# A change to a kernel

A Trainium2 kernel in Tile for eight cores. Each change is traced through the code before it is run; then its result is given, and at the end why.

## The inputs

From the reference program:

~~~python
D_MODEL = 1024
BATCH = 1
SEQ = 1024
DEPTH = 1
N_META = 16
BLOCK = 128
META_PAD = BLOCK - N_META
RET_HEADS = 4
RET_DK = D_MODEL // 8
RET_DV = D_MODEL // 4
DIFF_HEADS = 8
DIFF_HD = D_MODEL // 16
DIFF_VD = 2 * DIFF_HD
CONV_WIDTH = D_MODEL
CONV_K = 3
N_BRANCH = 3
BRANCH_W = D_MODEL
D_FF = 4 * D_MODEL
EPS = 1e-6
NEG_INF = -1e30
IN_WIDTHS = (RET_HEADS * RET_DK, RET_HEADS * RET_DK, RET_HEADS * RET_DV, RET_HEADS * RET_DV,
             2 * DIFF_HEADS * DIFF_HD, 2 * DIFF_HEADS * DIFF_HD, DIFF_HEADS * DIFF_VD,
             CONV_WIDTH, CONV_WIDTH, CONV_WIDTH, N_BRANCH * D_MODEL)
D_IN = sum(IN_WIDTHS)
kernel_name = "hybrid_retention_diffattn_shortconv_block"
_drawn_inputs = setup_float32
def setup_float32(seed: int = 0) -> dict:
    key = jax.random.key(0)
    ks = jax.random.split(key, 13)
    nrm = jax.random.normal
    f32 = jnp.float32
    return {
        "x": nrm(ks[0], (BATCH, SEQ, D_MODEL), f32),
        "meta_tokens": nrm(ks[1], (N_META, D_MODEL), f32),
        "norm1_w": 1.0 + 0.02 * nrm(ks[2], (DEPTH, D_MODEL), f32),
        "w_in": nrm(ks[3], (DEPTH, D_MODEL, D_IN), f32) * D_MODEL ** -0.5,
        "conv_w": nrm(ks[4], (DEPTH, CONV_K, CONV_WIDTH), f32) * CONV_K ** -0.5,
        "diff_lambda": 0.1 * nrm(ks[5], (DEPTH, 4, DIFF_HD), f32),
        "diff_subln_w": 1.0 + 0.02 * nrm(ks[6], (DEPTH, DIFF_VD), f32),
        "w_branch": nrm(ks[7], (DEPTH, N_BRANCH, BRANCH_W, D_MODEL), f32) * BRANCH_W ** -0.5,
        "w_out": nrm(ks[8], (DEPTH, D_MODEL, D_MODEL), f32) * D_MODEL ** -0.5,
        "norm2_w": 1.0 + 0.02 * nrm(ks[9], (DEPTH, D_MODEL), f32),
        "w_up": nrm(ks[10], (DEPTH, D_MODEL, D_FF), f32) * D_MODEL ** -0.5,
        "w_down": nrm(ks[11], (DEPTH, D_FF, D_MODEL), f32) * D_FF ** -0.5,
        "final_norm_w": 1.0 + 0.02 * nrm(ks[12], (D_MODEL,), f32),
    }
def setup_float32(seed=0):
    import zlib
    import numpy as np
    out = dict(_drawn_inputs(seed))
    spreads = {}
    factors = {'diff_subln_w': 7.148, 'norm2_w': 3.545, 'final_norm_w': 2.875}
    for name, (base, spread) in spreads.items():
        noise = np.random.default_rng([zlib.crc32(name.encode()), seed]).standard_normal(out[name].shape)
        drawn = base * np.exp(spread * noise) if base else spread * noise
        out[name] = __import__('jax').numpy.asarray(drawn.astype(out[name].dtype))
    for name, factor in factors.items():
        out[name] = (out[name] * factor).astype(out[name].dtype)
    return out
def setup_inputs():
    return {k: jnp.asarray(v).astype(jnp.bfloat16) for k, v in setup_float32(0).items()}
~~~

## The kernel

This version passes the check below.

~~~python
import contextlib
import numpy as np
import ml_dtypes
import concourse.bass as bass
import concourse.tile as tile
from concourse import mybir
from concourse.libnrt import ArmIdentity, get_dma_mask_from_physical
BF = mybir.dt.bfloat16
F32 = mybir.dt.float32
ACT = mybir.ActivationFunctionType
ALU = mybir.AluOpType
AX = mybir.AxisListType
T = 1040
NM = 16
EPS = 1e-6
NB = 8
GRP = [list(range(8))]
def input_shard_spec():
    return {"conv_w": (None, None, ("core_a", "core_b", "hbm"))}
def _chip_peers():
    arms = [ArmIdentity(k, n=512) for k in range(512)]
    at = {(a.node_id_4, a.logical): a.pa for a in arms}
    return {int(a): [at[a.node_id_4, a.logical - a.logical % 8 + r] for r in range(8)] for a in arms}
def _consts():
    bf = ml_dtypes.bfloat16
    sq = np.zeros((128, 256), np.float32)
    sq[:, 0:128] = np.eye(128)
    q = np.arange(128)
    sq[:, 128:256] = np.where(q[:, None] >= q[None, :], 0.0, -1e30)
    pos = np.arange(T, dtype=np.float64)
    kaug = np.zeros((8, 2, T), np.float64)
    for h in range(8):
        slope = 2.0 ** (-(h + 1))
        kaug[h, 0] = slope * 32 * (pos // 32)
        kaug[h, 1] = slope * (pos % 32)
    ret = np.zeros((8, 128, 260), np.float32)
    i = np.arange(128, dtype=np.float64)
    for c in range(8):
        h = c // 2
        lg = np.log1p(-np.exp2(-5.0 - h))
        d = i[None, :] - i[:, None]
        ks = 128.0 ** -0.5
        ret[c, :, 0:128] = np.where(d >= 0, ks * np.exp(lg * np.maximum(d, 0)), 0.0)
        ret[c, :, 128:256] = np.exp(lg * (i + 1.0))[None, :]
        ret[c, :, 256] = ks * np.exp(lg * (127.0 - i))
        ret[c, :, 257] = np.exp(lg * 128.0)
        ret[c, 0:16, 258] = ks * np.exp(lg * (127.0 - np.arange(112, 128)))
    return sq.astype(bf), kaug.astype(bf), ret
def kernel(tc, ins, outs):
    nc = tc.nc
    out = outs[0]
    x = ins["x"]
    w_in = ins["w_in"]
    sq_np, kaug_np, ret_np = _consts()
    sq_d = nc.inline_tensor(sq_np, name="c_sq")
    kaug_d = nc.inline_tensor(kaug_np, name="c_kaug")
    ret_d = nc.inline_tensor(ret_np, name="c_ret")
    peers = _chip_peers()
    with tc.tile_pool(name="cst", bufs=1) as cst, \
         tc.tile_pool(name="xch", bufs=1) as xch, \
         tc.tile_pool(name="wst2", bufs=1) as wst2, \
         contextlib.ExitStack() as ctx:
        sq = cst.tile([128, 256], BF, name="sq")
        ident = sq[:, 0:128]
        mbias = sq[:, 128:256]
        rows = cst.tile([32, 128], BF, name="rows")
        colw = cst.tile([128, 32], F32, name="colw")
        mhalf = cst.tile([128, 1], F32, name="mhalf")
        ones = cst.tile([128, 128], BF, name="ones")
        gin = xch.tile([128, 8, 3, 128], BF, name="gin")
        din = xch.tile([128, 8, 128], BF, name="din")
        cin = xch.tile([128, 8, 128], BF, name="cin")
        rin = xch.tile([128, 8, 2, 128], BF, name="rin")
        qk = xch.tile([128, 2, T], BF, name="qk")
        def big():
            return wst2.tile([128, 8, 1024], BF, name="big", tag="big", bufs=6)
        nc.gpsimd.memset(mhalf[:], -0.5)
        nc.gpsimd.memset(ones[:], 1.0 / 256)
        def rstd_of(pool, ms, p, tag):
            r = pool.tile([128, 1], F32, name=tag, tag=tag, bufs=4)
            nc.gpsimd.tensor_tensor(r[0:p], ms, mhalf[0:p, 0:1], ALU.pow)
            return r
        with tc.tile_pool(name="sB", bufs=1, side="right") as sB, \
             tc.tile_pool(name="ps", bufs=1, space=bass.MemoryType.PSUM) as ps, \
             tc.collective(replica_groups=GRP, shared_outs=[gin[:], din[:], cin[:], rin[:], qk[:]], sems=5) as cc:
            sem_g, sem_d, sem_c, sem_r, sem_x = cc.sems
            poolA = tc.tile_pool(name="sA", bufs=1, side="left")
            s1 = poolA.__enter__()
            def proj_ps():
                return ps.tile([128, 512], F32, name="pj", tag="pj", bufs=2)
            def tr_ps(tag="trp"):
                return ps.tile([128, 1024], BF, name="trp", tag=tag, bufs=2)
            def xtile(name):
                return s1.tile([128, T], BF, name=name, tag="xt", bufs=4)
            def xtileB(name):
                return sB.tile([128, T], BF, name=name, tag="xtb", bufs=4)
            nc.scalar.dma_start(out=sq[:], in_=sq_d[:, :])
            xs = [s1.tile([128, 2, T], BF, name="xs", tag="S", bufs=2) for i in range(2)]
            xt = [xtile("xt")] + [xs[i // 2][:, i % 2, :] for i in range(4)] + [xtileB("xt") for t in range(4)]
            for t in (1, 2, 0, 3, 4):
                src = ins["meta_tokens"][:, :] if t == 0 else x[0, (t - 1) * 128:t * 128, :]
                nc.sync.dma_start(out=xt[t][0:(NM if t == 0 else 128), 0:1024], in_=src)
            nc.scalar.dma_start(out=rows[0:8, :], in_=ins["norm1_w"][0, :].rearrange("(k p) -> k p", p=128))
            nc.gpsimd.dma_start(out=rows[8:16, :], in_=ins["norm2_w"][0, :].rearrange("(k p) -> k p", p=128))
            nc.gpsimd.dma_start(out=rows[16:19, :], in_=ins["conv_w"][0, :, :])
            nc.gpsimd.dma_start(out=rows[19:20, :], in_=ins["diff_subln_w"][:, :])
            pid = nc.sync.partition_id()
            off = pid * 128
            hoff = (pid // 2) * 128
            wv = w_in[0].rearrange("(k p) n -> p k n", p=128)
            def wtile(pool, tag, bufs, *cols):
                w = pool.tile([128, 8, sum(c[2] for c in cols)], BF, name="w", tag=tag, bufs=bufs)
                at = 0
                for o, b, sz in cols:
                    nc.sync.dma_start(out=w[:, :, at:at + sz], in_=wv[:, :, bass.ds(o + b, sz)])
                    at += sz
                return w
            kq = [s1.tile([128, T], BF, name=f"kq{m}") for m in range(2)]
            qq = [s1.tile([128, 1024], BF, name=f"qq{m}") for m in range(2)]
            for m in range(2):
                nc.vector.memset(qq[m][64:66, :], 1.0)
            rc = s1.tile([128, 260], F32, name="rc")
            w_dq = wtile(s1, "A", 2, (off, 3072, 128))
            w_dk = wtile(s1, "A", 2, (off, 4096, 128))
            w_v = wtile(s1, "wv", 1, (off, 1024, 128), (off, 5120, 128))
            for t in range(5, 9):
                nc.sync.dma_start(out=xt[t][:, 0:1024], in_=x[0, (t - 1) * 128:t * 128, :])
            for m in range(2):
                nc.sync.dma_start(out=kq[m][64:66, :], in_=kaug_d[bass.ds(pid, 1), :, :].rearrange("a r t -> (a r) t"))
            lamt = s1.tile([128, 256], BF, name="lamt", tag="AT", bufs=2)
            nc.sync.dma_start(out=lamt[:], in_=ins["diff_lambda"][0].rearrange("a b -> (a b)").partition_broadcast(128))
            w_rx = wtile(sB, "wc", 2, (hoff + (pid % 2) * 512, 0, 128))
            nc.sync.dma_start(out=rc[:], in_=ret_d[bass.ds(pid, 1), :, :].rearrange("a p n -> (a p) n"))
            w_rg = wtile(sB, "wc", 2, (off, 2048, 128))
            wbr = {}
            def load_wbr(b):
                wbr[b] = big()
                nc.sync.dma_start(out=wbr[b][:], in_=ins["w_branch"][0, b].rearrange("(k p) n -> p k n", p=128))
            w_g = [wtile(sB, "xtb", 4, (pid * 384, 9216 + i * 128, 128)) for i in range(3)]
            w_cb = wtile(sB, "xtb", 4, (off, 6144, 128))
            load_wbr(1)
            load_wbr(0)
            w_cc = wtile(sB, "wc", 2, (off, 7168, 128))
            load_wbr(2)
            wout = big()
            nc.sync.dma_start(out=wout[:], in_=ins["w_out"][0].rearrange("(k p) n -> p k n", p=128))
            wupv = ins["w_up"][0].rearrange("(k p) n -> p k n", p=128)
            wdnv = ins["w_down"][0].rearrange("(k p) n -> p k n", p=128)
            wup = [big(), big()]
            nc.sync.dma_start(out=wup[0][:], in_=wupv[:, :, 0:1024])
            w_cx = wtile(sB, "wc", 2, (off, 8192, 128))
            nc.sync.dma_start(out=wup[1][:], in_=wupv[:, :, 1024:2048])
            META, H0, H1 = (0, NM), (NM, 512), (NM + 512, 512)
            def projT(w, chunks, evac, wo=0):
                for (c0, n) in chunks:
                    pt = proj_ps()
                    for k in range(8):
                        nc.tensor.matmul(pt[:, 0:n], lhsT=w[:, k, wo:wo + 128], rhs=hT[:, k, c0:c0 + n],
                                         start=(k == 0), stop=(k == 7))
                    with tc.high_priority():
                        evac(pt, c0, n)
            def ev_dq(pt, c0, n):
                nc.scalar.mul(qq[0][0:64, c0 - NM:c0 - NM + n], pt[0:64, 0:n], 0.125)
                nc.scalar.mul(qq[1][0:64, c0 - NM:c0 - NM + n], pt[64:128, 0:n], 0.125)
            def ev_dk(pt, c0, n):
                nc.vector.tensor_copy(kq[0][0:64, c0:c0 + n], pt[0:64, 0:n])
                nc.vector.tensor_copy(kq[1][0:64, c0:c0 + n], pt[64:128, 0:n])
            V = s1.tile([128, 9, 256], BF, name="V")
            def projV(t, eng):
                p = NM if t == 0 else 128
                c0 = 0 if t == 0 else NM + (t - 1) * 128
                pt = proj_ps()
                for k in range(8):
                    nc.tensor.matmul(pt[0:p, 0:256], lhsT=hT[:, k, c0:c0 + p], rhs=w_v[:, k, :], start=(k == 0), stop=(k == 7))
                if eng is nc.scalar:
                    nc.scalar.copy(V[0:p, t, :], pt[0:p, 0:256])
                else:
                    nc.vector.tensor_copy(V[0:p, t, :], pt[0:p, 0:256])
            qdT, kd = xtile("qdT"), xtile("kd")
            qT, kT = qk[:, 0, NM:T], qk[:, 1, :]
            intraT = rc[:, 0:128]
            qdec = rc[:, 128:256]
            rx = xtile("rx")
            def ev_rx(pt, c0, n):
                nc.scalar.copy(rx[:, c0:c0 + n], pt[:, 0:n])
            def exchange_qk():
                for arm in tc.SwitchCoreId([mybir.EngineType.Pool], n=512):
                    rank = arm.logical % 8
                    for to in (rank, rank ^ 1):
                        dst, me = peers[int(arm)][to], peers[int(arm)][rank]
                        mask = get_dma_mask_from_physical(me.phys, dst.phys)
                        assert mask.bit_count() == 16
                        cc.remote_dma(qk[:, rank % 2, :], rx[:], remote_sem=sem_x, pid=dst.pnc, routing_id=dst.rid, dma_engine_mask=mask)
                cc.wait_inc(sem_x, 32, acquire=[qk[:]])
            hT = sB.tile([128, 8, T], BF, name="hT")
            n1 = [colw[:, k:k + 1] for k in range(8)]
            cw = [colw[:, 16 + k:17 + k] for k in range(3)]
            sub_w = colw[:, 19:20]
            trb = {}
            def square(t, eng):
                p = NM if t == 0 else 128
                junk = s1.tile([128, T], BF, name="junk", tag="P", bufs=4)
                ss = s1.tile([128, 1], F32, name="ss", tag="ss", bufs=5)
                if eng is nc.scalar:
                    nc.scalar.activation(junk[0:p, 0:1024], xt[t][0:p, 0:1024], ACT.Square, accum_out=ss[0:p])
                else:
                    nc.vector.scalar_tensor_tensor(junk[0:p, 0:1024], xt[t][0:p, 0:1024], 1.0, xt[t][0:p, 0:1024],
                                                   op0=ALU.mult, op1=ALU.mult, accum_out=ss[0:p])
                nc.gpsimd.tensor_scalar(ss[0:p], ss[0:p], 1.0 / 1024, EPS, op0=ALU.mult, op1=ALU.add)
                nc.gpsimd.tensor_tensor(ss[0:p], ss[0:p], mhalf[0:p, 0:1], ALU.pow)
                return ss
            def scale(t, rs):
                p = NM if t == 0 else 128
                nc.vector.tensor_scalar_mul(xt[t][0:p, 0:1024], xt[t][0:p, 0:1024], rs[0:p])
            def trans(t):
                i = (t - 1) % 4
                if i == 0:
                    for q in range(4):
                        trb[q] = tr_ps("trp" if q < 2 else "sp")
                for k in range(8):
                    o = (k % 2) * 512 + i * 128
                    nc.tensor.transpose(trb[k // 2][:, o:o + 128], xt[t][:, k * 128:(k + 1) * 128], ident)
            def trans_evac(c0, on_act):
                for k in (0, 2, 1, 3, 4, 6, 5, 7):
                    src = trb[k // 2][:, (k % 2) * 512:(k % 2) * 512 + 512]
                    if k // 2 in on_act:
                        nc.scalar.activation(hT[:, k, c0:c0 + 512], src, ACT.Copy, scale=n1[k])
                    else:
                        nc.vector.tensor_scalar_mul(hT[:, k, c0:c0 + 512], src, n1[k])
            with tc.manual_schedule(engines={mybir.EngineType.PE, mybir.EngineType.Activation, mybir.EngineType.DVE, mybir.EngineType.Pool}):
                warm = ps.tile([128, 512], F32, name="ov", tag="ov", bufs=2)
                for i in range(40):
                    nc.tensor.matmul(warm[:, 0:128], lhsT=ones[:], rhs=ones[:], start=True, stop=True)
                cps = proj_ps()
                nc.tensor.matmul(cps[:, 0:8], lhsT=rows[0:8, :], rhs=ident[0:8, 0:8], start=True, stop=True)
                r1 = square(1, nc.scalar)
                r2 = square(2, nc.vector)
                nc.vector.tensor_copy(colw[:, 0:8], cps[:, 0:8])
                r3 = square(3, nc.scalar)
                scale(1, r1)
                trans(1)
                scale(2, r2)
                trans(2)
                r4 = square(4, nc.scalar)
                scale(3, r3)
                trans(3)
                r0 = square(0, nc.scalar)
                scale(4, r4)
                trans(4)
                scale(0, r0)
                trans_evac(NM, (1, 3))
                projT(w_dq, [H0], ev_dq)
                r5 = square(5, nc.scalar)
                mps = tr_ps("ov")
                for k in range(8):
                    nc.tensor.transpose(mps[:, k * 128:k * 128 + NM], xt[0][0:NM, k * 128:(k + 1) * 128], ident[0:NM, 0:NM])
                nc.vector.tensor_mul(hT[:, :, 0:NM], mps[:].rearrange("p (k c) -> p k c", k=8)[:, :, 0:NM],
                                     colw[:, 0:8].unsqueeze(2).to_broadcast([128, 8, NM]))
                r6 = square(6, nc.scalar)
                projT(w_dk, [H0, META], ev_dk)
                r7 = square(7, nc.scalar)
                projV(1, nc.vector)
                scale(5, r5)
                projV(2, nc.vector)
                r8 = square(8, nc.vector)
                trans(5)
                projV(3, nc.scalar)
                scale(6, r6)
                trans(6)
                projV(4, nc.scalar)
                scale(7, r7)
                trans(7)
                projV(0, nc.scalar)
                scale(8, r8)
                trans(8)
                trans_evac(NM + 512, (1, 3))
            projT(w_dq, [H1], ev_dq)
            projT(w_dk, [H1], ev_dk)
            for t in range(5, 9):
                projV(t, nc.scalar)
            cps = tr_ps()
            nc.tensor.transpose(cps[:, 0:20], rows[0:20, :], ident[0:20, 0:20])
            nc.vector.tensor_copy(colw[:, 8:19], cps[:, 8:19])
            nc.vector.tensor_scalar_mul(colw[:, 19:20], cps[:, 19:20], 0.8)
            lamp = s1.tile([128, 2, 64], F32, name="lamp", tag="A", bufs=2)
            lams = s1.tile([128, 4], F32, name="lams")
            lt = lamt[:].rearrange("p (a b c) -> p a b c", a=2, b=2)
            nc.vector.tensor_mul(lamp[:], lt[:, :, 0, :], lt[:, :, 1, :])
            nc.vector.reduce_sum(lams[:, 0:2], lamp[:], axis=AX.X)
            nc.scalar.activation(lams[:, 0:2], lams[:, 0:2], ACT.Exp)
            nc.vector.tensor_sub(lams[:, 2:3], lams[:, 1:2], lams[:, 0:1])
            nc.vector.tensor_scalar_add(lams[:, 2:3], lams[:, 2:3], -0.2)
            nlam = lams[:, 2:3]
            dsend = s1.tile([128, 8, 128], BF, name="dsend", tag="xt", bufs=4)
            bnds = [0, 400, 912, 1040]
            def attn_block(b):
                n = NM + 128 * (b + 1)
                P = []
                s1t = []
                for m in range(2):
                    S = s1.tile([128, T], F32, name="S", tag="S", bufs=2)
                    mx = s1.tile([128, 4], F32, name="mx", tag="mx", bufs=4)
                    nch = 0
                    for ci in range(3):
                        lo, hi = bnds[ci], min(bnds[ci + 1], n)
                        if lo >= n:
                            break
                        nch += 1
                        sp = ps.tile([128, 512], F32, name="sp", tag="sp", bufs=2)
                        last = hi == n
                        nc.tensor.matmul(sp[:, 0:hi - lo], lhsT=qq[m][0:66, b * 128:(b + 1) * 128], rhs=kq[m][0:66, lo:hi],
                                         start=True, stop=not last)
                        if last:
                            nc.tensor.matmul(sp[:, n - 128 - lo:n - lo], lhsT=ident, rhs=mbias, start=False, stop=True)
                        nc.vector.tensor_scalar(S[:, lo:hi], sp[:, 0:hi - lo], 1.0, -3.0e38, op0=ALU.mult, op1=ALU.max,
                                                accum_out=mx[:, ci:ci + 1])
                    nmx = s1.tile([128, 1], F32, name="nmx", tag="nmx", bufs=4)
                    nc.vector.tensor_reduce(nmx[:], mx[:, 0:nch], axis=AX.X, op=ALU.max, negate=True)
                    Pm = s1.tile([128, T], BF, name="P", tag="P", bufs=4)
                    sm = s1.tile([128, 1], F32, name="sm", tag="sm", bufs=6)
                    nc.scalar.activation(Pm[:, 0:n], S[:, 0:n], ACT.Exp, bias=nmx[:], accum_out=sm[:])
                    P.append(Pm)
                    s1t.append(sm)
                cf = s1.tile([128, 4], F32, name="cf", tag="cf", bufs=3)
                nc.vector.reciprocal(cf[:, 0:1], s1t[1][:])
                nc.vector.scalar_tensor_tensor(cf[:, 1:2], s1t[0][:], nlam, cf[:, 0:1], op0=ALU.mult, op1=ALU.mult)
                A = s1.tile([128, T], BF, name="A", tag="A", bufs=2)
                nc.vector.scalar_tensor_tensor(A[:, 0:n], P[1][:, 0:n], cf[:, 1:2], P[0][:, 0:n], op0=ALU.mult, op1=ALU.add)
                AT = s1.tile([128, 9, 128], BF, name="AT", tag="AT", bufs=2)
                pt = tr_ps()
                for kb in range(b + 1):
                    nc.tensor.transpose(pt[:, kb * 128:(kb + 1) * 128], A[:, NM + kb * 128:NM + (kb + 1) * 128], ident)
                ptm = tr_ps()
                nc.tensor.transpose(ptm[0:NM, 0:128], A[:, 0:NM], ident)
                nc.any.tensor_copy(AT[:, 0:b + 1, :].rearrange("p a c -> p (a c)"), pt[:, 0:(b + 1) * 128])
                nc.any.tensor_copy(AT[0:NM, 8, :], ptm[0:NM, 0:128])
                ov = ps.tile([128, 512], F32, name="ov", tag="ov", bufs=2)
                nc.tensor.matmul(ov[:, 0:128], lhsT=AT[0:NM, 8, :], rhs=V[0:NM, 0, 128:256], start=True, stop=False)
                for kb in range(b + 1):
                    nc.tensor.matmul(ov[:, 0:128], lhsT=AT[:, kb, :], rhs=V[:, kb + 1, 128:256], start=False, stop=kb == b)
                oj = s1.tile([128, 128], BF, name="oj", tag="oj", bufs=1)
                nc.scalar.activation(oj[:], ov[:, 0:128], ACT.Square, accum_out=cf[:, 2:3])
                nc.gpsimd.tensor_scalar(cf[:, 3:4], s1t[0][:], s1t[0][:], EPS, op0=ALU.mult, op1=ALU.mult)
                nc.gpsimd.tensor_scalar(cf[:, 2:3], cf[:, 2:3], 1.0 / 128, cf[:, 3:4], op0=ALU.mult, op1=ALU.add)
                rs = rstd_of(s1, cf[:, 2:3], 128, "rsd")
                on = s1.tile([128, 128], BF, name="on", tag="on", bufs=2)
                nc.scalar.activation(on[:], ov[:, 0:128], ACT.Copy, scale=rs[:])
                po = tr_ps()
                nc.tensor.transpose(po[:, 0:128], on[:], ident)
                nc.scalar.activation(dsend[:, b, :], po[:, 0:128], ACT.Copy, scale=sub_w)
            rsend = s1.tile([128, 8, 2, 128], BF, name="rsend", tag="wv", bufs=1)
            state = [None]
            def kdec(t0, t1):
                pk = tr_ps()
                for t in range(t0, t1):
                    p = NM if t == 0 else 128
                    c0 = 0 if t == 0 else NM + (t - 1) * 128
                    nc.tensor.transpose(pk[0:p, (t - t0) * 128:(t - t0 + 1) * 128], kT[:, c0:c0 + p], ident)
                f0 = t0
                if t0 == 0:
                    nc.vector.tensor_scalar_mul(kd[0:NM, 0:128], pk[0:NM, 0:128], rc[0:NM, 258:259])
                    f0 = 1
                nc.vector.tensor_scalar_mul(kd[:, f0 * 128:t1 * 128], pk[:, (f0 - t0) * 128:(t1 - t0) * 128], rc[:, 256:257])
            def ret_chunk(c):
                pkv = NM if c == 0 else 128
                kv = ps.tile([128, 512], F32, name="ov", tag="ov", bufs=2)
                nc.tensor.matmul(kv[:, 0:128], lhsT=kd[0:pkv, c * 128:(c + 1) * 128], rhs=V[0:pkv, c, 0:128], start=True, stop=True)
                stn = s1.tile([128, 128], F32, name="st", tag="st", bufs=2)
                if c == 0:
                    nc.vector.tensor_copy(stn[:], kv[:, 0:128])
                else:
                    nc.vector.scalar_tensor_tensor(stn[:], state[0][:], rc[:, 257:258], kv[:, 0:128], op0=ALU.mult, op1=ALU.add)
                state[0] = stn
                sb = s1.tile([128, 128], BF, name="sb", tag="sb", bufs=2)
                nc.gpsimd.tensor_copy(sb[:], stn[:])
                sc = ps.tile([128, 512], F32, name="ov", tag="ov", bufs=2)
                nc.tensor.matmul(sc[:, 0:128], lhsT=kT[:, NM + c * 128:NM + (c + 1) * 128], rhs=qT[:, c * 128:(c + 1) * 128],
                                 start=True, stop=True)
                scm = s1.tile([128, 128], BF, name="scm", tag="scm", bufs=2)
                nc.vector.tensor_mul(scm[:], sc[:, 0:128], intraT)
                yp = ps.tile([128, 512], F32, name="ov", tag="ov", bufs=2)
                nc.tensor.matmul(yp[:, 0:128], lhsT=V[:, c + 1, 0:128], rhs=scm[:], start=True, stop=False)
                nc.tensor.matmul(yp[:, 0:128], lhsT=sb[:], rhs=qdT[:, c * 128:(c + 1) * 128], start=False, stop=True)
                nc.any.tensor_copy(rsend[:, c, 0, :], yp[:, 0:128])
            projT(w_rx, [META, H0, H1], ev_rx)
            exchange_qk()
            for b in range(2):
                attn_block(b)
            for h in range(2):
                nc.vector.tensor_mul(qdT[:, h * 512:(h + 1) * 512].rearrange("p (c i) -> p c i", i=128),
                                     qT[:, h * 512:(h + 1) * 512].rearrange("p (c i) -> p c i", i=128),
                                     qdec.unsqueeze(1).to_broadcast([128, 4, 128]))
            kdec(0, 8)
            for b in range(2, 4):
                attn_block(b)
                ret_chunk(2 * (b - 2))
                ret_chunk(2 * (b - 2) + 1)
            for b in range(4, 6):
                attn_block(b)
                ret_chunk(2 * (b - 2))
                ret_chunk(2 * (b - 2) + 1)
            def ev_rg(pt, c0, n):
                b0 = (c0 - NM) // 128
                th = sB.tile([128, 512], F32, name="th", tag="th", bufs=2)
                nc.scalar.activation(th[:, 0:n], pt[:, 0:n], ACT.Tanh, scale=0.5)
                nc.vector.scalar_tensor_tensor(rsend[:, b0:b0 + 4, 1, :], th[:, 0:n].rearrange("p (s f) -> p s f", s=4), 1.0,
                                               pt[:, 0:n].rearrange("p (s f) -> p s f", s=4), op0=ALU.add, op1=ALU.mult)
            projT(w_rg, [H0, H1], ev_rg)
            cc.remote_dma_broadcast_einops(rin[:].rearrange("p s a f -> p s (a f)"), rsend[:].rearrange("p s a f -> p s (a f)"),
                                           remote_sem=sem_r, rearrange="R p S f -> S p R f")
            for b in range(6, 8):
                attn_block(b)
            cc.remote_dma_broadcast_einops(din[:], dsend[:], remote_sem=sem_d, rearrange="R p S f -> S p R f")
            cc.wait_inc(sem_r, 16, acquire=[rin[:]])
            yc = s1.tile([128, 8, 128], BF, name="yc", tag="xt", bufs=4)
            ysq = s1.tile([128, 8, 128], BF, name="ysq", tag="xt", bufs=4)
            rsl = s1.tile([128, 4], F32, name="rsl")
            rv = rin[:].rearrange("p (h e) a f -> p e a h f", e=2)
            ycv = yc[:].rearrange("p (h e) f -> p e h f", e=2)
            yqv = ysq[:].rearrange("p (h e) f -> p e h f", e=2)
            def v4(t):
                return t[:].rearrange("p (h f) -> p h f", h=4)
            pm = ps.tile([128, 512], F32, name="sp", tag="sp", bufs=2)
            for e in range(2):
                nc.tensor.matmul(pm[:], lhsT=ones[:], rhs=rv[:, e, 0], start=(e == 0), stop=(e == 1))
            for e in range(2):
                nc.vector.tensor_sub(ycv[:, e], rv[:, e, 0], v4(pm))
                nc.scalar.activation(yqv[:, e], ycv[:, e], ACT.Square)
            pv = ps.tile([128, 512], F32, name="sp", tag="sp", bufs=2)
            for h in range(4):
                for e in range(2):
                    nc.tensor.matmul(pv[:, h:h + 1], lhsT=ysq[:, 2 * h + e, :], rhs=ones[:, 0:1], start=(e == 0), stop=(e == 1))
            nc.vector.tensor_scalar(rsl[:, 0:4], pv[:, 0:4], EPS, None, op0=ALU.add)
            nc.gpsimd.tensor_tensor(rsl[:, 0:4], rsl[:, 0:4], mhalf[:].to_broadcast([128, 4]), ALU.pow)
            dg = s1.tile([128, 4, 128], BF, name="dg", tag="xt", bufs=4)
            for h in range(4):
                nc.vector.tensor_scalar_mul(dg[:, h, :], ident, rsl[:, h:h + 1])
            rb = ps.tile([128, 512], F32, name="sp", tag="sp", bufs=2)
            nc.tensor.matmul(rb[:], lhsT=ones[:], rhs=dg[:].rearrange("p h f -> p (h f)"), start=True, stop=True)
            for e in range(2):
                nc.vector.scalar_tensor_tensor(ycv[:, e], ycv[:, e], 128.0, v4(rb), op0=ALU.mult, op1=ALU.mult)
                nc.vector.tensor_mul(rv[:, e, 0], ycv[:, e], rv[:, e, 1])
            poolA.__exit__(None, None, None)
            s2w = ctx.enter_context(tc.tile_pool(name="s2w", bufs=1, side="left", reuse_waits="tile"))
            late = [s2w.tile([128, 8, 1024], BF, name=f"late{i}") for i in range(3)]
            nc.sync.dma_start(out=late[0][:], in_=wupv[:, :, 2048:3072])
            wup += late[0:2]
            gsend = sB.tile([128, 8, 3, 128], BF, name="gsend")
            for gi in range(3):
                def ev_g(pt, c0, n, gi=gi):
                    th = sB.tile([128, 512], F32, name="th", tag="th", bufs=2)
                    nc.scalar.activation(th[:, 0:n], pt[:, 0:n], ACT.Tanh, scale=0.5)
                    b0 = (c0 - NM) // 128
                    nc.vector.tensor_scalar(gsend[:, b0:b0 + 4, gi, :], th[:].rearrange("p (s f) -> p s f", s=4), 0.5, 0.5,
                                            op0=ALU.mult, op1=ALU.add)
                projT(w_g[gi], [H0, H1], ev_g)
            cc.remote_dma_broadcast_einops(gin[:].rearrange("p s a f -> p s (a f)"), gsend[:].rearrange("p s a f -> p s (a f)"),
                                           remote_sem=sem_g, rearrange="R p S f -> S p R f")
            cbs, ccs, u, yv = xtileB("cbs"), xtileB("ccs"), xtileB("u"), xtileB("yv")
            def ev_cb(pt, c0, n):
                nc.scalar.copy(cbs[:, c0 - NM:c0 - NM + n], pt[:, 0:n])
            projT(w_cb, [H0, H1], ev_cb)
            def ev_cc(pt, c0, n):
                nc.scalar.copy(ccs[:, c0:c0 + n], pt[:, 0:n])
            projT(w_cc, [META, H0, H1], ev_cc)
            def ev_cx(pt, c0, n):
                nc.vector.tensor_mul(u[:, c0:c0 + n], pt[:, 0:n], ccs[:, c0:c0 + n])
                if c0 < NM:
                    return
                o = slice(c0 - NM, c0 - NM + n)
                nc.vector.tensor_scalar_mul(yv[:, o], u[:, c0 - 2:c0 - 2 + n], cw[0])
                nc.vector.scalar_tensor_tensor(yv[:, o], u[:, c0 - 1:c0 - 1 + n], cw[1], yv[:, o], op0=ALU.mult, op1=ALU.add)
                nc.vector.scalar_tensor_tensor(yv[:, o], u[:, c0:c0 + n], cw[2], yv[:, o], op0=ALU.mult, op1=ALU.add)
                nc.vector.tensor_mul(cbs[:, o], cbs[:, o], yv[:, o])
            projT(w_cx, [META, H0, H1], ev_cx)
            csend = cbs[:, 0:1024].rearrange("p (s f) -> p s f", s=8)
            cc.remote_dma_broadcast_einops(cin[:], csend, remote_sem=sem_c, rearrange="R p S f -> S p R f")
            for i in (1, 2):
                nc.gpsimd.tensor_copy(late[i][:, 0, 0:1], csend[:, 7, 127:128])
            cc.wait_inc(sem_d, 16, acquire=[din[:]])
            cc.wait_inc(sem_g, 16, acquire=[gin[:]])
            cc.wait_inc(sem_c, 16, acquire=[cin[:]])
        with tc.tile_pool(name="s2", bufs=1, side="right", reuse_waits="tile") as s2, \
             tc.tile_pool(name="ps2", bufs=1, space=bass.MemoryType.PSUM, reuse_waits="tile") as ps2:
            SP_ORDER = tc.manual_schedule(engines={mybir.EngineType.SP})
            SP_ORDER.__enter__()
            xr = s2.tile([128, 1024], BF, name="xr")
            fnw = s2.tile([128, 1024], BF, name="fnw")
            nc.sync.dma_start(out=xr[:], in_=x[0, bass.ds(off, 128), :])
            nc.sync.dma_start(out=fnw[:], in_=ins["final_norm_w"][:].partition_broadcast(128))
            nc.sync.dma_start(out=late[1][:], in_=wupv[:, :, 3072:4096])
            nc.sync.dma_start(out=late[2][:], in_=wdnv[:, 0:8, :])
            wdn = late[2:]
            for i in range(1, 4):
                w = big()
                nc.sync.dma_start(out=w[:], in_=wdnv[:, i * 8:(i + 1) * 8, :])
                wdn.append(w)
            SP_ORDER.__exit__(None, None, None)
            def pb():
                return ps2.tile([128, 512], F32, name="pb", tag="pb", bufs=4)
            ginf = gin[:].rearrange("p s a f -> p (s a f)")
            acc = s2.tile([128, 1024], F32, name="acc")
            mT = s2.tile([128, 8, 128], BF, name="mT")
            mTf = mT[:].rearrange("p k f -> p (k f)")
            def branch(bi, b, act):
                for jh in range(2):
                    pt = pb()
                    for jj in range(4):
                        j = jh * 4 + jj
                        for k in range(8):
                            nc.tensor.matmul(pt[:, jj * 128:(jj + 1) * 128], lhsT=wbr[b][:, k, j * 128:(j + 1) * 128],
                                             rhs=act[:, k, :], start=(k == 0), stop=(k == 7))
                    sl = slice(jh * 512, (jh + 1) * 512)
                    g = ginf[:, b * 1024 + jh * 512:b * 1024 + (jh + 1) * 512]
                    if bi == 0:
                        nc.vector.tensor_mul(acc[:, sl], pt[:], g)
                    else:
                        tm = s2.tile([128, 512], F32, name="tm", tag="tm", bufs=2)
                        nc.vector.tensor_mul(tm[:], pt[:], g)
                        nc.vector.tensor_add((mTf if bi == 2 else acc)[:, sl], tm[:], acc[:, sl])
            branch(0, 1, din)
            branch(1, 0, rin[:, :, 0])
            branch(2, 2, cin)
            x1 = s2.tile([128, 1024], F32, name="x1")
            h2 = s2.tile([128, 1024], BF, name="h2", tag="h2")
            h2T = s2.tile([128, 8, 128], BF, name="h2T")
            sst = s2.tile([128, 12], F32, name="sst")
            jk = s2.tile([128, 512], BF, name="jk", tag="jk", bufs=2)
            for j in range(2):
                sl = slice(j * 512, (j + 1) * 512)
                pt = pb()
                for k in range(8):
                    nc.tensor.matmul(pt[:], lhsT=mT[:, k, :], rhs=wout[:, k, sl], start=(k == 0), stop=(k == 7))
                nc.vector.tensor_add(h2[:, sl], pt[:], xr[:, sl])
                nc.vector.tensor_add(x1[:, sl], pt[:], xr[:, sl])
                pt2 = ps2.tile([128, 1024], BF, name="pt2", tag="pt2", bufs=1)
                for k in range(4):
                    nc.tensor.transpose(pt2[:, k * 128:(k + 1) * 128], h2[:, j * 512 + k * 128:j * 512 + (k + 1) * 128], ident)
                for k in range(4):
                    kk = j * 4 + k
                    if k % 2 == 0:
                        nc.vector.tensor_scalar_mul(h2T[:, kk, :], pt2[:, k * 128:(k + 1) * 128], colw[:, 8 + kk:9 + kk])
                    else:
                        nc.scalar.activation(h2T[:, kk, :], pt2[:, k * 128:(k + 1) * 128], ACT.Copy, scale=colw[:, 8 + kk:9 + kk])
            for j in range(2):
                nc.scalar.activation(jk[:], x1[:, j * 512:(j + 1) * 512], ACT.Square, accum_out=sst[:, j:j + 1])
            nc.vector.tensor_add(sst[:, 2:3], sst[:, 0:1], sst[:, 1:2])
            nc.vector.tensor_scalar(sst[:, 2:3], sst[:, 2:3], 1.0 / 1024, EPS, op0=ALU.mult, op1=ALU.add)
            nc.vector.reciprocal(sst[:, 3:4], sst[:, 2:3])
            uT = s2.tile([128, 32, 128], BF, name="uT")
            for f4 in range(8):
                pt = pb()
                for fi in range(4):
                    f = f4 * 4 + fi
                    for k in range(8):
                        nc.tensor.matmul(pt[:, fi * 128:(fi + 1) * 128], lhsT=wup[f // 8][:, k, (f % 8) * 128:(f % 8 + 1) * 128],
                                         rhs=h2T[:, k, :], start=(k == 0), stop=(k == 7))
                rl = s2.tile([128, 512], F32, name="rl", tag="rl", bufs=2)
                nc.scalar.activation(rl[:], pt[:], ACT.Relu)
                nc.vector.tensor_mul(uT[:, f4 * 4:(f4 + 1) * 4, :].rearrange("p a c -> p (a c)"), rl[:], rl[:])
            x2 = s2.tile([128, 1024], F32, name="x2")
            parts = [(0, 512), (512, 256), (768, 256)]
            pd = [ps2.tile([128, 512], F32, name=f"pd{i}") for i in range(3)]
            def down(pi, f):
                c0, n = parts[pi]
                nc.tensor.matmul(pd[pi][:, 0:n], lhsT=uT[:, f, :], rhs=wdn[f // 8][:, f % 8, c0:c0 + n], start=(f == 0), stop=(f == 31))
            for f in range(24):
                for pi in range(3):
                    down(pi, f)
            for pi, (c0, n) in enumerate(parts):
                for f in range(24, 32):
                    down(pi, f)
                nc.vector.scalar_tensor_tensor(x2[:, c0:c0 + n], pd[pi][:, 0:n], sst[:, 3:4], x1[:, c0:c0 + n], op0=ALU.mult, op1=ALU.add)
                jk = s2.tile([128, 512], BF, name="jk", tag="jk", bufs=2)
                nc.scalar.activation(jk[:, 0:n], x2[:, c0:c0 + n], ACT.Square, accum_out=sst[:, 4 + pi:5 + pi])
            nc.vector.tensor_scalar(sst[:, 7:8], sst[:, 4:5], sst[:, 5:6], EPS * 1024, op0=ALU.add, op1=ALU.add)
            nc.vector.tensor_scalar(sst[:, 8:9], sst[:, 7:8], sst[:, 6:7], 1.0 / 1024, op0=ALU.add, op1=ALU.mult)
            rs3 = rstd_of(s2, sst[:, 8:9], 128, "rs3")
            fo = s2.tile([128, 4, 256], BF, name="fo")
            ev = wst2.tile([128, 4, 8, 256], BF, name="ev", tag="big", bufs=6)
            outv = out[0].rearrange("(r p) (c f) -> p c r f", p=128, c=4)
            for c in range(4):
                nc.vector.scalar_tensor_tensor(fo[:, c, :], x2[:, c * 256:(c + 1) * 256], rs3[:], fnw[:, c * 256:(c + 1) * 256],
                                               op0=ALU.mult, op1=ALU.mult)
            with tc.collective(replica_groups=GRP, shared_outs=[ev[:]], sems=4) as c2:
                for arm in tc.SwitchCoreId([mybir.EngineType.Pool], n=512):
                    rank = arm.logical % 8
                    dst = peers[int(arm)][0]
                    masks = [get_dma_mask_from_physical(p.phys, dst.phys) for p in peers[int(arm)]]
                    for c in range(4 if rank else 0):
                        c2.remote_dma(ev[:, c, rank, :], fo[:, c, :], remote_sem=c2.sems[c], pid=dst.pnc, routing_id=dst.rid,
                                      dma_engine_mask=masks[rank])
                    if rank == 0:
                        c2.wait_entry_barrier(synchronizes=[ev[:]])
                        for c in range(4):
                            c2.wait_inc(c2.sems[c], sum(m.bit_count() for m in masks[1:]), acquire=[ev[:, c]])
            with tc.If(pid == 0):
                nc.sync.dma_start(out=out[0, 0:128, :], in_=fo[:].rearrange("p c f -> p (c f)"))
                for c in range(4):
                    nc.sync.dma_start(out=outv[:, c, 1:8], in_=ev[:, c, 1:8])
~~~

## The check

Each version is built for the chip and then run in the instruction-level simulator with its race detector on. The run must end, and the outputs must be finite and agree with the reference within bounds. A version can fail by a data race, a semaphore race, a deadlock, NaN or inf, wrong values, a read of memory that it has not written, or a refusal by the build. The simulator fills memory that was never written with NaN and refuses most reads of bytes that still belong to an earlier tile. Tile gives a tile its slot at its first write; tiles of one tag take their slots in the order in which the code first writes them, while other ready work may be reordered; a deadlock over slots is found when the kernel is built.

## Change 1, to the kernel above

~~~diff
--- before.py
+++ after.py
@@ -65,6 +65,7 @@
         mbias = sq[:, 128:256]
         rows = cst.tile([32, 128], BF, name="rows")
         colw = cst.tile([128, 32], F32, name="colw")
+        rsl = cst.tile([128, 4], F32, name="rsl")
         mhalf = cst.tile([128, 1], F32, name="mhalf")
         ones = cst.tile([128, 128], BF, name="ones")
         gin = xch.tile([128, 8, 3, 128], BF, name="gin")
@@ -410,29 +411,66 @@
                                            remote_sem=sem_r, rearrange="R p S f -> S p R f")
             for b in range(6, 8):
                 attn_block(b)
+            cbs = xtile("cbs")
+            def ev_cb(pt, c0, n):
+                nc.scalar.copy(cbs[:, c0 - NM:c0 - NM + n], pt[:, 0:n])
+            projT(w_cb, [H0, H1], ev_cb)
+            u = xtileB("u")
+            def ev_cc(pt, c0, n):
+                nc.scalar.copy(u[:, c0:c0 + n], pt[:, 0:n])
+            projT(w_cc, [META, H0, H1], ev_cc)
+            def ev_cx(pt, c0, n):
+                nc.vector.tensor_mul(u[:, c0:c0 + n], pt[:, 0:n], u[:, c0:c0 + n])
+                if c0 < NM:
+                    return
+                o = slice(c0 - NM, c0 - NM + n)
+                yv = sB.tile([128, 512], BF, name="th", tag="th", bufs=2)
+                nc.vector.tensor_scalar_mul(yv[:], u[:, c0 - 2:c0 - 2 + n], cw[0])
+                nc.vector.scalar_tensor_tensor(yv[:], u[:, c0 - 1:c0 - 1 + n], cw[1], yv[:], op0=ALU.mult, op1=ALU.add)
+                nc.vector.scalar_tensor_tensor(yv[:], u[:, c0:c0 + n], cw[2], yv[:], op0=ALU.mult, op1=ALU.add)
+                nc.vector.tensor_mul(cbs[:, o], cbs[:, o], yv[:])
+            projT(w_cx, [META, H0, H1], ev_cx)
+            csend = cbs[:, 0:1024].rearrange("p (s f) -> p s f", s=8)
+            cc.remote_dma_broadcast_einops(cin[:], csend, remote_sem=sem_c, rearrange="R p S f -> S p R f")
             cc.remote_dma_broadcast_einops(din[:], dsend[:], remote_sem=sem_d, rearrange="R p S f -> S p R f")
             cc.wait_inc(sem_r, 16, acquire=[rin[:]])
-            yc = s1.tile([128, 8, 128], BF, name="yc", tag="xt", bufs=4)
-            ysq = s1.tile([128, 8, 128], BF, name="ysq", tag="xt", bufs=4)
-            rsl = s1.tile([128, 4], F32, name="rsl")
+            yc = qk[:, 0, 0:1024].rearrange("p (a f) -> p a f", a=8)
+            ysq = qk[:, 1, 0:1024].rearrange("p (a f) -> p a f", a=8)
             rv = rin[:].rearrange("p (h e) a f -> p e a h f", e=2)
-            ycv = yc[:].rearrange("p (h e) f -> p e h f", e=2)
-            yqv = ysq[:].rearrange("p (h e) f -> p e h f", e=2)
+            ycv = yc.rearrange("p (h e) f -> p e h f", e=2)
+            yqv = ysq.rearrange("p (h e) f -> p e h f", e=2)
             def v4(t):
                 return t[:].rearrange("p (h f) -> p h f", h=4)
             pm = ps.tile([128, 512], F32, name="sp", tag="sp", bufs=2)
             for e in range(2):
-                nc.tensor.matmul(pm[:], lhsT=ones[:], rhs=rv[:, e, 0], start=(e == 0), stop=(e == 1))
+                i_pm = nc.tensor.matmul(pm[:], lhsT=ones[:], rhs=rv[:, e, 0], start=(e == 0), stop=(e == 1))
             for e in range(2):
                 nc.vector.tensor_sub(ycv[:, e], rv[:, e, 0], v4(pm))
                 nc.scalar.activation(yqv[:, e], ycv[:, e], ACT.Square)
             pv = ps.tile([128, 512], F32, name="sp", tag="sp", bufs=2)
             for h in range(4):
                 for e in range(2):
-                    nc.tensor.matmul(pv[:, h:h + 1], lhsT=ysq[:, 2 * h + e, :], rhs=ones[:, 0:1], start=(e == 0), stop=(e == 1))
+                    i_pv = nc.tensor.matmul(pv[:, h:h + 1], lhsT=ysq[:, 2 * h + e, :], rhs=ones[:, 0:1], start=(e == 0), stop=(e == 1))
+            gsend = sB.tile([128, 8, 3, 128], BF, name="gsend")
+            for gi in range(3):
+                def ev_g(pt, c0, n, gi=gi):
+                    th = sB.tile([128, 512], F32, name="th", tag="th", bufs=2)
+                    nc.scalar.activation(th[:, 0:n], pt[:, 0:n], ACT.Tanh, scale=0.5)
+                    b0 = (c0 - NM) // 128
+                    nc.vector.tensor_scalar(gsend[:, b0:b0 + 4, gi, :], th[:].rearrange("p (s f) -> p s f", s=4), 0.5, 0.5,
+                                            op0=ALU.mult, op1=ALU.add)
+                if gi < 2:
+                    projT(w_g[gi], [H0, H1], ev_g)
+                else:
+                    with tc.issue_after(i_pm.ins):
+                        projT(w_g[gi], [H0], ev_g)
+                    with tc.issue_after(i_pv.ins):
+                        projT(w_g[gi], [H1], ev_g)
+            cc.remote_dma_broadcast_einops(gin[:].rearrange("p s a f -> p s (a f)"), gsend[:].rearrange("p s a f -> p s (a f)"),
+                                           remote_sem=sem_g, rearrange="R p S f -> S p R f")
             nc.vector.tensor_scalar(rsl[:, 0:4], pv[:, 0:4], EPS, None, op0=ALU.add)
             nc.gpsimd.tensor_tensor(rsl[:, 0:4], rsl[:, 0:4], mhalf[:].to_broadcast([128, 4]), ALU.pow)
-            dg = s1.tile([128, 4, 128], BF, name="dg", tag="xt", bufs=4)
+            dg = sB.tile([128, 4, 128], BF, name="th", tag="th", bufs=2)
             for h in range(4):
                 nc.vector.tensor_scalar_mul(dg[:, h, :], ident, rsl[:, h:h + 1])
             rb = ps.tile([128, 512], F32, name="sp", tag="sp", bufs=2)
@@ -443,40 +481,9 @@
             poolA.__exit__(None, None, None)
             s2w = ctx.enter_context(tc.tile_pool(name="s2w", bufs=1, side="left", reuse_waits="tile"))
             late = [s2w.tile([128, 8, 1024], BF, name=f"late{i}") for i in range(3)]
-            nc.sync.dma_start(out=late[0][:], in_=wupv[:, :, 2048:3072])
             wup += late[0:2]
-            gsend = sB.tile([128, 8, 3, 128], BF, name="gsend")
-            for gi in range(3):
-                def ev_g(pt, c0, n, gi=gi):
-                    th = sB.tile([128, 512], F32, name="th", tag="th", bufs=2)
-                    nc.scalar.activation(th[:, 0:n], pt[:, 0:n], ACT.Tanh, scale=0.5)
-                    b0 = (c0 - NM) // 128
-                    nc.vector.tensor_scalar(gsend[:, b0:b0 + 4, gi, :], th[:].rearrange("p (s f) -> p s f", s=4), 0.5, 0.5,
-                                            op0=ALU.mult, op1=ALU.add)
-                projT(w_g[gi], [H0, H1], ev_g)
-            cc.remote_dma_broadcast_einops(gin[:].rearrange("p s a f -> p s (a f)"), gsend[:].rearrange("p s a f -> p s (a f)"),
-                                           remote_sem=sem_g, rearrange="R p S f -> S p R f")
-            cbs, ccs, u, yv = xtileB("cbs"), xtileB("ccs"), xtileB("u"), xtileB("yv")
-            def ev_cb(pt, c0, n):
-                nc.scalar.copy(cbs[:, c0 - NM:c0 - NM + n], pt[:, 0:n])
-            projT(w_cb, [H0, H1], ev_cb)
-            def ev_cc(pt, c0, n):
-                nc.scalar.copy(ccs[:, c0:c0 + n], pt[:, 0:n])
-            projT(w_cc, [META, H0, H1], ev_cc)
-            def ev_cx(pt, c0, n):
-                nc.vector.tensor_mul(u[:, c0:c0 + n], pt[:, 0:n], ccs[:, c0:c0 + n])
-                if c0 < NM:
-                    return
-                o = slice(c0 - NM, c0 - NM + n)
-                nc.vector.tensor_scalar_mul(yv[:, o], u[:, c0 - 2:c0 - 2 + n], cw[0])
-                nc.vector.scalar_tensor_tensor(yv[:, o], u[:, c0 - 1:c0 - 1 + n], cw[1], yv[:, o], op0=ALU.mult, op1=ALU.add)
-                nc.vector.scalar_tensor_tensor(yv[:, o], u[:, c0:c0 + n], cw[2], yv[:, o], op0=ALU.mult, op1=ALU.add)
-                nc.vector.tensor_mul(cbs[:, o], cbs[:, o], yv[:, o])
-            projT(w_cx, [META, H0, H1], ev_cx)
-            csend = cbs[:, 0:1024].rearrange("p (s f) -> p s f", s=8)
-            cc.remote_dma_broadcast_einops(cin[:], csend, remote_sem=sem_c, rearrange="R p S f -> S p R f")
-            for i in (1, 2):
-                nc.gpsimd.tensor_copy(late[i][:, 0, 0:1], csend[:, 7, 127:128])
+            for i in range(3):
+                nc.gpsimd.tensor_copy(late[i][:, 0, 0:1], gsend[:, 7, 2, 127:128])
             cc.wait_inc(sem_d, 16, acquire=[din[:]])
             cc.wait_inc(sem_g, 16, acquire=[gin[:]])
             cc.wait_inc(sem_c, 16, acquire=[cin[:]])
@@ -488,6 +495,7 @@
             fnw = s2.tile([128, 1024], BF, name="fnw")
             nc.sync.dma_start(out=xr[:], in_=x[0, bass.ds(off, 128), :])
             nc.sync.dma_start(out=fnw[:], in_=ins["final_norm_w"][:].partition_broadcast(128))
+            nc.sync.dma_start(out=late[0][:], in_=wupv[:, :, 2048:3072])
             nc.sync.dma_start(out=late[1][:], in_=wupv[:, :, 3072:4096])
             nc.sync.dma_start(out=late[2][:], in_=wdnv[:, 0:8, :])
             wdn = late[2:]
~~~

### Trace

1. Inventory of the diff, in order.
   - `rsl` moves from `s1` to `cst` (16 bytes, fp32 [128, 4]).
   - The conv block moves ahead of the `din` send. `cbs` takes `s1` tag `xt`, `u` takes `sB` tag `xtb` and also holds the old `ccs`, and `yv` becomes a 512-column tile in tag `th`. The `sem_c` send now precedes the `sem_d` send.
   - `yc` and `ysq` become views of `qk`.
   - The gate block moves before the `rsl` arithmetic, with `issue_after` on `i_pm` and `i_pv`. `gsend` is now live while `s1` is open.
   - `dg` moves to tag `th`.
   - The load of `late[0]` moves into the SP-ordered section, and three one-column Pool copies from `gsend` now touch `late[0..2]`.

2. `rsl`. The first write is `nc.vector.tensor_scalar(rsl[:, 0:4], pv[:, 0:4], ...)`, with one PSUM input, followed by the Pool `pow` on SBUF and the `dg` reads. No reader precedes the write. Closed.

3. Does `cbs` obtain an `xt` slot? First writes in tag `xt` are `xt[0]`, `rx`, `dsend` (in `attn_block(0)`), `qdT`, `kd`, `cbs`. `kd` can use the slot of `xt[0]`, dead after the meta transposes. `cbs` can use the slot of `rx`, whose last readers are the two sends of `exchange_qk`, long before. Neither depends on later code.

4. Does `u` obtain an `xtb` slot? The four slots hold `w_g[0..2]` and `w_cb` once xt[5..8] are gone. All three `w_g` tiles are read only by code after `u`, so only `w_cb` can free a slot. Its last readers are the H1 matmuls of `projT(w_cb, ...)`, whose evacuation writes `cbs`, already closed. A strictly rotating choice would make `u` wait for `w_g[0]`, and the two `pj` buffers would then close a cycle. The slots are however taken from a free pool, so the slot of `w_cb` serves and no cycle forms.

5. In-place `u`. `ev_cc` writes 0..15, 16..527 and 528..1039. `ev_cx` META turns 0..15 into products. For H0, c0 = 16: columns 16..527 are multiplied, then the taps read 14..525, 15..526 and 16..527, all products. For H1, c0 = 528: the taps start at 526, already a product from H0. Each C value is consumed once before being overwritten. The exactly aligned elementwise overlap reads C at the same index it writes. `yv[:]` is 512 wide and n is 512. `cbs[:, o]` covers 0..511 and 512..1023, and `csend` reads 0..1023. Values match the former form.

6. Conv weights. Tag `wc` runs `w_rx`, `w_rg`, `w_cc`, `w_cx` with two slots. `w_cc` waits for the matmuls of `w_rx` and `w_cx` for those of `w_rg`, both earlier in the code. The `cw` columns are written by the `colw[:, 8:19]` copy before the attention blocks.

7. `yc` and `ysq` in `qk`. Could a remote write still land? Each core receives two sends of 16 increments, one from itself and one from rank^1, and `cc.wait_inc(sem_x, 32, acquire=[qk[:]])` takes both. The Trainium skill's DMA page states that only the full count means all data has landed. No other send targets `qk`. Local readers of `qT` and `kT` are the `qdT` products, `kdec` and `ret_chunk` 0..7, all before in code, so the writes of `ycv` are held by write-after-read edges. `rin`, another shared output, is likewise written locally after its acquire.

8. View shapes. `qk[:, 0, 0:1024]` with a=8 gives [128, 8, 128], and `qk[:, 1, 0:1024]` starts 2080 bytes in, element aligned. `ysq[:, 2 * h + e, :]` is a 128 by 128 operand. `yc.rearrange` acts on an access pattern, so dropping `[:]` is correct. Columns 1024..1039 are not read by either.

9. Tag `th`. Order: two from `ev_rg`, two `yv`, six gate tiles, then `dg`. `dg` is 1024 bytes in a 2048-byte slot and needs the fifth gate tile freed. Gate 2 H0 is behind `i_pm` and H1 behind `i_pv`. Both are earlier PE instructions, depending on `rin`, `yc` and `ysq`, none of which needs `dg` or gate data. Pool's `rsl` pow may sit behind the gate send, but the gates do not need `rsl`. No backward edge exists.

10. PSUM. `pm`, `pv` and `rb` rotate over two `sp` banks, and gates and conv use the two `pj` banks. The eight `pv` matmuls stay in h, e order; each column's pair finishes before the next `start=True`, so clearing the bank's bits harms no open sum. Gate matmuls between them go to other banks.

11. Space. With 32-byte padding:
   - `cst`: 512+256+128+32+32+256 = 1216.
   - `xch`: 6144+2048+2048+4096+4160 = 18496.
   - `big`: 98304.
   - `s1`: xt 8320, S 8320, kq 4160, qq 4096, rc 1056, A 4160, wv 4096, AT 4608, V 4608, P 8320, oj/on/rsd 896, st/sb/scm 2048, other small 736 = 55424.
   - `sB`: 8320+4096+16640+4096+6144 = 39296.

   The total is 212736 against about 208 KiB. It fits with about 100 bytes left. The later phase grows by only 32 bytes.

12. `late`. Each Pool copy reads `gsend[:, 7, 2, 127:128]`, written by gate 2 H1, and is the first write of its tile, behind the releases of the `s1` tiles underneath, `cbs` and `dsend` included as send sources. The SP loads then overwrite the full tiles, ordered by a write-after-write edge. `wup[2]` is `late[0]`, loaded before the up projection reads it. `gsend` lives in `sB`, still open.

13. Sends. The order is r, c, d, g and the waits are r, d, g, c, each with its own semaphore and count 16. Every core issues its r send before waiting on r, and the other sends need no remote data beyond what was acquired earlier.

14. Weighing. The riskiest new access is the local write of `yc` into `qk`, closed by the 32-count acquire and the tracked readers. Next is the slot of `u`, closed by free-pool allocation after `w_cb`; third is the space margin of about 100 bytes. No certain fault was found, so the forecast is a pass, with residual doubt on the slot and the margin.

Verdict before the run: it passes the check (chance of passing: 82 in 100).

### Result

The version passed the check.

## Why change 1 passed

A near version deadlocked:

~~~text
concourse.bass_interp.DeadlockException: Deadlock detected!
Tile ccs_2243 (needed by I-2275, InstTensorCopy from kernel.py::419) is waiting for a slot of tag 'xtb' of pool 'sB' (bufs=4); all of that tag's slots are held by cbs_2242, w_174, w_176, w_178.
Tile pj_2286 (needed by I-2287, InstMatmult from kernel.py::159) is waiting for a slot of tag 'pj' (without tag= or offset=, a tile's tag is its name) of pool 'ps' (bufs=2); all of that tag's slots are held by pj_2266, pj_2276.
If the tiles on a line above must be live at the same time, raise bufs= for their tag or give some of them another tag.
[cut]
~~~

From that version to this one:

~~~diff
--- before.py
+++ after.py
@@ -412,20 +412,22 @@
             for b in range(6, 8):
                 attn_block(b)
-            cbs, ccs, u, yv = xtileB("cbs"), xtileB("ccs"), xtileB("u"), xtileB("yv")
+            cbs = xtile("cbs")
             def ev_cb(pt, c0, n):
                 nc.scalar.copy(cbs[:, c0 - NM:c0 - NM + n], pt[:, 0:n])
             projT(w_cb, [H0, H1], ev_cb)
+            u = xtileB("u")
             def ev_cc(pt, c0, n):
-                nc.scalar.copy(ccs[:, c0:c0 + n], pt[:, 0:n])
+                nc.scalar.copy(u[:, c0:c0 + n], pt[:, 0:n])
             projT(w_cc, [META, H0, H1], ev_cc)
             def ev_cx(pt, c0, n):
-                nc.vector.tensor_mul(u[:, c0:c0 + n], pt[:, 0:n], ccs[:, c0:c0 + n])
+                nc.vector.tensor_mul(u[:, c0:c0 + n], pt[:, 0:n], u[:, c0:c0 + n])
                 if c0 < NM:
                     return
                 o = slice(c0 - NM, c0 - NM + n)
-                nc.vector.tensor_scalar_mul(yv[:, o], u[:, c0 - 2:c0 - 2 + n], cw[0])
-                nc.vector.scalar_tensor_tensor(yv[:, o], u[:, c0 - 1:c0 - 1 + n], cw[1], yv[:, o], op0=ALU.mult, op1=ALU.add)
-                nc.vector.scalar_tensor_tensor(yv[:, o], u[:, c0:c0 + n], cw[2], yv[:, o], op0=ALU.mult, op1=ALU.add)
-                nc.vector.tensor_mul(cbs[:, o], cbs[:, o], yv[:, o])
+                yv = sB.tile([128, 512], BF, name="th", tag="th", bufs=2)
+                nc.vector.tensor_scalar_mul(yv[:], u[:, c0 - 2:c0 - 2 + n], cw[0])
+                nc.vector.scalar_tensor_tensor(yv[:], u[:, c0 - 1:c0 - 1 + n], cw[1], yv[:], op0=ALU.mult, op1=ALU.add)
+                nc.vector.scalar_tensor_tensor(yv[:], u[:, c0:c0 + n], cw[2], yv[:], op0=ALU.mult, op1=ALU.add)
+                nc.vector.tensor_mul(cbs[:, o], cbs[:, o], yv[:])
             projT(w_cx, [META, H0, H1], ev_cx)
             csend = cbs[:, 0:1024].rearrange("p (s f) -> p s f", s=8)
~~~

The place most likely to break was the supply of `xtb` slots once the conv block ran before the gate block. The four slots then hold `w_g[0]`, `w_g[1]`, `w_g[2]` and `w_cb`, and only `w_cb` is finished with before the gates.

The near version put `cbs`, `ccs`, `u` and `yv` all in that tag. Its message says that `ccs_2243` waits for a slot while `cbs_2242`, `w_174`, `w_176` and `w_178` hold all four. The three `w` tiles are likely the gate weights, with `cbs` in the slot of `w_cb`. They are freed only by the gate projections, which come later and need `pj`. Both `pj` slots are held, likely by the w_cc projections whose evacuation needs `ccs`. That closes the cycle.

In this version `cbs = xtile("cbs")` goes to the `xt` tag, where the tiles of `xt[0]` and `rx` are dead. `ccs` is folded into `u`, and `yv` uses `th`, so `u = xtileB("u")` is the only new `xtb` tile and takes the slot of `w_cb`. The fold is sound because each C value is read once, at the index that is overwritten, and the taps read only finished products.

In the first kernel the gates preceded conv, so the `w_g` slots were free. The rule comes from the message and the stated slot rule: a tile must get its slot without help from code that is itself held up by that tile's wait.

On a chip. No chip run of this version is shown, and a pass in the simulator leaves that open.

The trace in hindsight. The forecast was right, and step 4 decided it: three `w_g` tiles stay held, one new tile is asked for, and one slot is freed by `w_cb`. 

Step 4 rested partly on "taken from a free pool", which was not printed in the code. The near message supports it: `cbs_2242` got a slot while three `w` tiles kept theirs, whereas strict rotation would have given it that of `w_g[0]`.

Step 11 recounts to 1216 + 18496 + 98304 + 55424 + 39296 = 212736 bytes against about 208 KiB, and the build accepted it. The pass also settles for the checker the local writes of `yc` and `ysq` into `qk` in step 7, where the 32 counts are two sends of 16.

To carry over. When a block moves ahead of one whose weights share its slot tag, count how many slots are freed before the moved block's first writes, and compare that with the new tiles it asks of that tag. Check also whether the projections that would free the rest need a PSUM tag held by the waiting evacuations.
